# A change to a kernel

A Trainium2 kernel in raw Bass. Each change is traced through the code before it is run; then its result is given, and at the end why.

## The inputs

From the reference program:

~~~python
D_MODEL = 1024
BATCH = 1
SEQ = 1024
DEPTH = 2
SSM_HEADS = 16
SSM_HEAD_DIM = 64
SSM_INNER = SSM_HEADS * SSM_HEAD_DIM
SSM_GROUPS = 2
SSM_STATE = 128
SSM_CONV = 5
SSM_CHUNK = 128
SSM_XBC = SSM_INNER + 2 * SSM_GROUPS * SSM_STATE
POOL_WIDTH = D_MODEL
POOL_WINDOWS = (2, 4, 8, 16)
POOL_GROUP = POOL_WIDTH // len(POOL_WINDOWS)
EVEN_IN = SSM_INNER + SSM_XBC + 2 * SSM_HEADS + POOL_WIDTH
EVEN_MIX = SSM_INNER + POOL_WIDTH
ATT_HEADS = 8
ATT_HEAD_DIM = 64
ATT_BLOCK = 128
REL_BUCKETS = 32
REL_MAX_DIST = 128
FF = 2816
FF_CONV = 3
EPS = 1e-6
N_EVEN = (DEPTH + 1) // 2
N_ODD = DEPTH // 2
kernel_name = 'hybrid_ssd_pool_diffattn_encoder'
~~~

The reference program's inputs, by name, type and shape:

~~~text
x: float32 [1, 1024, 1024]
c: float32 [1, 1024]
norm_g: float32 [2, 4, 1024]
w_ada: float32 [2, 1024, 6144]
b_ada: float32 [2, 6144]
e_w_in: float32 [1, 1024, 3616]
e_conv_w: float32 [1, 5, 1536]
e_conv_b: float32 [1, 1536]
e_dt_bias: float32 [1, 2, 16]
e_a_log: float32 [1, 2, 16]
e_d_skip: float32 [1, 16]
e_ssm_norm: float32 [1, 1024]
e_pool_w: float32 [1, 4, 256, 256]
e_pool_scale: float32 [1, 1024]
e_w_out: float32 [1, 2048, 1024]
o_w_qkv: float32 [1, 1024, 3072]
o_lam_q1: float32 [1, 64]
o_lam_k1: float32 [1, 64]
o_lam_q2: float32 [1, 64]
o_lam_k2: float32 [1, 64]
o_subln: float32 [1, 128]
o_w_o: float32 [1, 1024, 1024]
rel_table: float32 [32, 8]
f_w_up: float32 [2, 1024, 5632]
f_conv_w: float32 [2, 3, 2816]
f_conv_b: float32 [2, 2816]
f_w_down: float32 [2, 2816, 1024]
~~~

## The kernel

This version passes the check below. Parts that the changes do not touch are left out, as marked.

~~~python
from contextlib import ExitStack
import numpy as np
import concourse.bass as bass
from concourse import mybir
P = 128
SEQ = 1024
D = 1024
KT = D // P
CH = SEQ // P
HALF = 512
SSM_HEADS, SSM_HEAD_DIM, SSM_GROUPS, SSM_STATE = 16, 64, 2, 128
HPG = SSM_HEADS // SSM_GROUPS
SSM_XBC = 1024 + 2 * SSM_GROUPS * SSM_STATE
POOL_WINDOWS = (2, 4, 8, 16)
ATT_HEADS, ATT_DH = 8, 64
# ... lines 16 to 25 left out
P_BADA, P_C, P_SSMN, P_PSC, P_SUBLN = 0, 96, 104, 112, 120
P_NG, P_CW = 0, 64
P_FCW, P_FCB, P_CB = 0, 66, 110
# ... lines 29 to 33 left out
ADA_PE, ADA_DVE = (0, 1, 2, 4, 6), (3, 5, 7)
ADA_IN_XS = (1, 1, 1, 1, 1, 0, 1, 1, 1, 1, 1, 0)
def build(nc, io, out):
    ctx = ExitStack()
    with ctx:
        base = (nc.sbuf_base + 31) // 32 * 32
        KB = 1024
        def at(name, kb, shape, dt=F32):
            return nc.alloc_sbuf_tensor_at(name, shape, dt, offset=base + int(kb * KB))
# ... lines 43 to 56 left out
        xin = at("x_in", AR, [P, CH, D])
        rows = at("param_rows", AR + 32, [P, 4, P])
        onehot = at("onehot", AR + 34, [32, 2048])
        frow = at("bias_rows", AR + 34, [ATT_HEADS, 2048])
        relt = at("rel_table", AR + 42, [32, ATT_HEADS])
# ... lines 62 to 73 left out
        pool_w = at("pool_w", AR + 33, [P, 8, 256])
        edge = at("pool_edge", AR + 41, [P, 4, 16])
        dt_row = at("dt_rows", AR + 42, [P, SEQ])
        MS = AR + 82
# ... lines 78 to 86 left out
        lamv = at("lam_v", MS + 3.875, [P, 8])
# ... lines 88 to 95 left out
        pG = ctx.enter_context(nc.psum_tensor("psum_gemm", [P, 2, 1024], F32))
        pM = ctx.enter_context(nc.psum_tensor("psum_misc", [P, 2, 1024], F32))
        def scratch(name, shape):
            return nc.dram_tensor(name, shape, F32, kind="Internal").ap()
# ... lines 100 to 112 left out
        s_par, s_xin = sem("params_then_resident_loaded2"), [sem("x_then_resident_loaded0"), sem("x_then_resident_loaded1")]
        s_atl, s_lam, s_f, s_fc, s_fs = (sem("att_tables_then_resident_loaded3"), sem("lambda_steps"), sem("bias_rows_done"),
# ... lines 115 to 118 left out
        s_parT, s_parC = sem("params_transposed"), sem("params_copied")
        s_cs = sem("silu_c_done")
        s_xT, s_xC = sem("x_transposed"), sem("x_copied")
# ... lines 122 to 125 left out
        s_arow, s_arowC = sem("ada_row_done"), sem("ada_row_copied")
        s_sq, s_squ, s_std, s_rs, s_R = sem("squared"), sem("squares_summed"), sem("std_done"), sem("rstd_done"), sem("rstd_rows")
# ... lines 128 to 136 left out
        s_pconst = sem("pool_const_then_ffn_act_saved")
# ... lines 138 to 147 left out
        def load_unit(sp, u0, i, src):
            s, nk = u0 % 2, src.shape[1]
# ... lines 150 to 152 left out
        def split_hi(act, u0, i=0):
# ... lines 154 to 157 left out
            act.activation(w_hi[:, s], w_raw[:, s], ACT.Copy).then_inc(s_hi, 1)
# ... lines 159 to 217 left out
        def rows_pe(pe, e, h=None):
            pe.wait_ge(s_rs, one_b[e] + (h or 0) + 1)
            for c in range(CH) if h is None else half_cols(h):
                last = pe.transpose(pM[:, rows_slot(e), c * P:(c + 1) * P], rs[:, c:c + 1].to_broadcast([P, P]), ident[:])
            last.then_inc(s_R, 1)
        def std_act(act, e, h=None):
            c = slice(0, 8) if h is None else slice(4 * h, 4 * h + 4)
            act.wait_ge(s_squ, one_b[e] + (h or 0) + 1)
            act.activation(std[:, c], pM[:, 1, c], ACT.Sqrt, bias=eps[:, 0:1], scale=1.0 / D).then_inc(s_std, 1)
        def rstd_dve(dve, e, h=None):
            c = slice(0, 8) if h is None else slice(4 * h, 4 * h + 4)
            dve.wait_ge(s_std, one_b[e] + (h or 0) + 1)
# ... lines 230 to 248 left out
        def shift_act(act, e, u):
            act.wait_ge(s_used, u + 2)
            act.activation(cv[:].rearrange("p x b -> p (x b)"), shift_ps(e), ACT.Copy).then_inc(s_cv, 1)
# ... lines 252 to 283 left out
        def residual(who, eng, e, g, a=None, u=None):
# ... lines 285 to 299 left out
            elif who == "act":
                std_act(eng, e)
                if not last:
                    shift_act(eng, e, u)
                    for k in range(KT):
                        eng.wait_ge(s_resV, res_v(e, k))
                        eng.activation(Hf[:, k], X[:, k], ACT.Copy, scale=a(k)).then_inc(s_hf, 1)
# ... lines 307 to 343 left out
        def tail_first_pe(pe, e, u, dst):
            n = e // 2 - 1
            pe.wait_ge(s_wf, 32 * (n + 1))
            for h in range(2):
                c = (LO_H, HI_H)[h]
                pe.wait_ge(s_eva, EVA[e] + TAIL + 2 + 2 * h)
                for k in range(KT):
# ... lines 351 to 356 left out
                    if (h, k) == (0, 2):
                        pe.wait_ge(s_addV, add_v[e + 1])
                        pe.wait_ge(s_std, one_b[e] + 1)
# ... lines 360 to 371 left out
        def x_sums_pe(pe, e, h):
            pe.wait_ge(s_std, one_b[e])
# ... lines 374 to 379 left out
        def tail_act(act, e, u, a):
# ... lines 381 to 385 left out
            def unnormed(k, h):
                c = (LO_H, HI_H)[h]
                act.wait_ge(s_resV, RES[e] + KT * h + k + 1)
                act.activation(Hf[:, k, c], X[:, k, c], ACT.Copy, scale=a(k)).then_inc(s_hf, 1)
# ... lines 390 to 449 left out
                step(k, 0)
            split_lo(dve, u + 1)
            for k in range(KT):
                step(k, 1)
                if k:
                    x_square(k, 0)
                if k >= 3:
                    x_square(k - 2, 1)
            x_square(6, 1)
            x_square(7, 1)
            shift_dve(dve, e)
        def lo_pool(n):
            return 0
        lo_base = [sum(KT - lo_pool(m) for m in range(n)) for n in range(6)]
        def norm(who, eng, e, src, a, b, between=None, after_first=None):
            between = between or (lambda eng: None)
            n = splits[e]
            np = lo_pool(n)
            def lo(k, done):
                eng.wait_ge(s_nh, KT * n + k + 1)
                if b and who == "pool":
                    eng.wait_ge(s_nt, k + 1)
                if b and who == "dve":
                    i = eng.scalar_tensor_tensor(Hl[:, k], O[:, k], b(k), Hh[:, k].bitcast(F32), ALU.add, ALU.subtract)
                else:
                    i = eng.tensor_tensor(Hl[:, k], O[:, k], Hh[:, k].bitcast(F32), ALU.subtract)
                i.then_inc(done, 1)
            if who == "pe":
                if e == 0:
# ... lines 479 to 485 stand in the diff
                std_act(eng, e)
                between(eng)
                for k in range(KT):
                    eng.wait_ge(s_t1, t1_b[e] + k + 1)
                    if e:
                        eng.wait_ge(s_pair, KT * (e // 2 - 1) + k + 1)
                    if b:
                        eng.activation(Hh[:, k], O[:, k], ACT.Identity, bias=b(k)).then_inc(s_nh, 1)
                        if 1 <= k <= np:
                            eng.wait_ge(s_nh, KT * n + k)
                            eng.activation(O[:, k - 1], O[:, k - 1], ACT.Identity, bias=b(k - 1)).then_inc(s_nt, 1)
                    else:
# ... lines 498 to 503 stand in the diff
                for k in scale_dve(eng, e, src, a):
                    if not np and k:
                        lo(k - 1, s_nlV)
                    if k == 1 and after_first:
                        after_first(eng)
                for k in range(np or KT - 1, KT):
                    lo(k, s_nlV)
                eng.wait_ge(s_nlV, lo_base[n + 1])
                if np:
                    eng.wait_ge(s_nlP, np * (n + 1))
            else:
                between(eng)
                for k in range(np):
                    lo(k, s_nlP)
        def normed(pe, e, also=None):
            n = splits[e]
            np = lo_pool(n)
            def wait(k):
                if k < np:
                    pe.wait_ge(s_nlP, np * n + k + 1)
                else:
                    pe.wait_ge(s_nlV, lo_base[n] + k - np + 1)
                if also:
                    also(k)
            return wait
        def a_of(n):
            return lambda k: coef[:, n, k:k + 1]
        def mod_of(layer, which):
            return lambda k: mods[:, layer * 48 + which * 8 + k:layer * 48 + which * 8 + k + 1]
        def ada_owner(b):
            if b < ADA_START:
                return s_adaV, ADA_DVE.index(b) + 1
            return s_adaV, len(ADA_DVE) + b - ADA_START + 1
# ... lines 537 to 564 left out
        def ada_pe(pe, b):
            pe.wait_ge(*ada_owner(b))
            if b >= ADA_END:
                r = b - ADA_END
                pe.matmul(pG[0:NR, 0, 512:768], pick[:, NR - 1 - r:2 * NR - 1 - r], ada_part(b), start=(r == 0),
                          stop=(b == ADA_ALL - 1), skip_group_check=True).then_inc(s_red, 1)
                return
            if b >= ADA_START:
                r = b - ADA_START
                pe.matmul(pM[0:NR, 1, 512:768], pick[:, NR - 1 - r:2 * NR - 1 - r], ada_r[b % 2][:], start=(r == 0),
                          stop=(r == NR - 1), skip_group_check=True).then_inc(s_red, 1)
                return
            for m in range(2):
                last = pe.matmul(pM[:, 1, 512 + 2 * b + m:513 + 2 * b + m], ada_part(b)[:, m * P:(m + 1) * P],
                                 ones[:, 0:1], start=True, stop=True)
            last.then_inc(s_red, 1)
        def ada_load(sp, b):
            if b >= ADA_START + 2:
                sp.wait_ge(*ada_owner(b - 2))
            l, c = divmod(b * 256, 6 * D)
            sp.dma_start(ada_w[:, b % 2], unit_src(io["w_ada"][l], 0, 8, c, 256)).then_inc(s_adaL[b % 2], 16)
        w_in = io["e_w_in"][0]
        w_out = io["e_w_out"][0]
        def pool_tile(j):
            return 2 * (3 - j // 2) + j % 2
        def in_cols(u):
            if u < U_U:
                return 1024 + SSM_XBC + 32 - P
            if u < U_XS:
                return 1024 + SSM_XBC + 32 + pool_tile(u - U_U) * P
            if u < U_Z:
                return 1024 + (u - U_XS) * P
            return (u - U_Z) * P
        def ada_of(u):
            if u < U_U:
                return []
            if u < U_XS:
                return [ADA_START + u - U_U - 2] if u >= U_U + 2 else []
            if u < U_Z:
                b = ADA_XS + sum(ADA_IN_XS[:u - U_XS])
                return list(range(b, b + ADA_IN_XS[u - U_XS]))
            if u - U_Z < 5:
                return [ADA_Z + 2 * (u - U_Z), ADA_Z + 2 * (u - U_Z) + 1]
# ... lines 608 to 644 stand in the diff
                if u + 3 < U_OUTB:
# ... lines 646 to 651 stand in the diff
                    q = (u + 1 - U_XS) // 6 * 4
                    sp.dma_start(x_dram[q:q + 4].rearrange("k p s -> p k s"), X[:, q:q + 4]).then_inc(s_xsp, 16)
            stream_rest(sp)
        def stream_rest(sp):
            def pairs(u0, n, src):
                with sp.Fori(0, n // 2) as i:
                    for s in range(2):
                        load_unit(sp, u0 + s, i, src(2 * i + s))
            pairs(U_OUTB + 2, 6, lambda j: unit_src(w_out, 8, 8, (j + 2) * P, P))
            pairs(U_OUTA, 8, lambda j: unit_src(w_out, 0, 8, j * P, P))
            ffn_stream(sp, 0, U_FFN0)
            wq = io["o_w_qkv"][0]
            ge(sp, s_wl, RING)
            for v in range(3 * ATT_HEADS):
                if v == 2:
                    ge(sp, s_pp, RING - 1)
                    load_first(sp, 4, U_ATT, [unit_src(wq, 0, 8, c * P, P) for c in (8, 0)])
                if v == 4:
                    sp.wait_ge(s_resV, res_v(4, KT - 1))
                    sp.dma_start(x_dram.rearrange("k p s -> p k s"), X[:]).then_inc(s_xsp, 16)
                h, j = v // 3, v % 3
                load_unit(sp, U_ATT + v, 0, unit_src(wq, 0, 8, (h + 8 * (1, 0, 2)[j]) * P, P))
            for j in range(8):
                if j == 4:
                    sp.wait_ge(s_xsp, X_BACK + 16)
                    sp.wait_ge(s_ol, 2 * KT)
                    sp.dma_start(X[:], x_dram.rearrange("k p s -> p k s")).then_inc(s_xsp, 16)
                load_unit(sp, U_WO + j, 0, unit_src(io["o_w_o"][0], 0, 8, j * P, P))
            ffn_stream(sp, 1, U_FFN1)
        def ffn_stream(sp, layer, u0):
            L = layer
            wu, wd = io["f_w_up"][L], io["f_w_down"][L]
# ... lines 684 to 730 left out
            for x in range(RING):
# ... lines 732 to 753 left out
                        load_piece(m)
                for r in range(4, 44):
                    if r not in range(22, 26) and res_step(r - 4) == x:
                        load_resident(r)
                if x == 135:
                    ge(sp, s_xf, 48 * L + 16)
                    ge(sp, s_pp, RING * L + 7 * 17 + 3)
                    n = KT if L else 4
                    sp.dma_start(X[:, 0:n], x_dram[0:n].rearrange("k p s -> p k s")).then_inc(s_xf, 16)
                m = x - RING_UP
                for n, step in enumerate(LATE_AT):
                    if not L and m == step:
                        late_load(sp, ADA_END + n)
                if not L and m == LATE_END:
                    ge(sp, s_red, ADA_ALL + 1)
                    sp.dma_start(X[:, 4:KT], x_dram[4:KT].rearrange("k p s -> p k s")).then_inc(s_xf, 16)
                if x == 150:
                    for r in range(22, 26):
                        load_resident(r)
        def setup_pool(pool):
            pool.memset(ident[:], 0.0).then_inc(s_ident, 1)
            pool.memset(ones[:], 1.0).then_inc(s_ident, 1)
            pool.memset(eps[:], EPS).then_inc(s_ident, 1)
            pool.memset(pick[:], 0.0).then_inc(s_ident, 1)
            pool.wait_ge(s_ident, 4)
            pool.memset(pick[:, NR - 1:NR], 1.0).then_inc(s_ident, 1)
            pool.affine_select(out=ident[:], in_=ident[:], compare_op=ALU.not_equal, fill=1.0, base=0,
                               pattern=[[-1, P]], channel_multiplier=1).then_inc(s_ident, 1)
            pool.wait_ge(s_fc, 4)
# ... lines 783 to 790 stand in the diff
                if j % 4 == 0:
                    pe.wait_ge(s_xin[j // 4], 16)
                if j >= 2:
                    pe.wait_ge(s_xC, j - 1)
                for c in range(CH):
                    last = pe.transpose(pG[:, j % 2, c * P:(c + 1) * P], xin[:, c, j * P:(j + 1) * P], ident[:])
                last.then_inc(s_xT, 1)
                if j == 3:
                    pe.wait_ge(s_par, 16 * 11)
# ... lines 800 to 823 stand in the diff
                    act.activation(cs_c[:], par[:, 0, P_C:P_C + 8], ACT.Silu).then_inc(s_cs, 1)
                act.wait_ge(s_xC, k + 1)
# ... lines 826 to 834 stand in the diff
            def copies(j0, j1):
                for j in range(j0, j1):
                    dve.wait_ge(s_xT, j + 1)
                    dve.tensor_copy(X[:, j], pG[:, j % 2]).then_inc(s_xC, 1)
            copies(0, 4)
            dve.wait_ge(s_parT, 1)
            for t in range(4):
                dve.tensor_copy(par[:, t, 0:PR[t]], pM[:, 0, t * P:t * P + PR[t]]).then_inc(s_parC, 1)
            copies(4, KT)
            dve.wait_ge(s_atl, 96)
            lv = lamv[0:64, 0:4].rearrange("p (a b) -> p a b", b=2)
            dve.tensor_tensor(lamv[0:64, 4:6], lv[:, :, 0], lv[:, :, 1], ALU.mult).then_inc(s_lam, 1)
            for k in range(1, KT):
                if k >= 2:
                    dve.wait_ge(s_addV, k - 1)
                add_squares(dve, 0, 0, k, s_addV)
            dve.wait_ge(s_lexp, 1)
            dve.scalar_tensor_tensor(nlam[:, 0:1], nlam[:, 2:3], -LAM_INIT, nlam[:, 1:2], ALU.add, ALU.subtract
                                     ).then_inc(s_lam, 1)
            dve.wait_ge(s_parC, 4)
            dve.tensor_scalar(nlam[:, 4:5], par[:, 0, P_SUBLN:P_SUBLN + 1], 1.0 - LAM_INIT, None, ALU.mult
# ... lines 856 to 866 stand in the diff
            last.then_inc(s_arow, 1)
        def ada_row_act(act, n):
            act.wait_ge(s_arow, max(n + 1, 2))
            act.activation(ada_row[0:1, n * 256:(n + 1) * 256], ada_row_ps(n), ACT.Copy).then_inc(s_arowC, 1)
        def ada_turn_pe(pe, n):
            b = ADA_PE[n]
            pe.wait_ge(s_arowC, n + 1)
            for m in range(2):
                last = pe.matmul(pM[:, 1, 512 + 2 * b + m:513 + 2 * b + m],
                                 ada_row[0:1, n * 256 + m * P:n * 256 + (m + 1) * P], ones[0:1, 0:1], start=True, stop=True,
# ... lines 877 to 896 stand in the diff
            for u in range(2):
                split_lo(dve, u)
            dve.wait_ge(s_red, ADA_START)
            dve.wait_ge(s_parC, 4)
            dve.tensor_tensor(mods[:, 0:16], pM[:, 1, 512:528], par[:, 0, 0:16], ALU.add).then_inc(s_mods, 1)
            dve.wait_ge(s_mods, 1)
            scale_coef(dve, 0, 0)
            dve.wait_ge(s_small, 1)
        def scale_coef(dve, layer, half):
            m = mods[:, layer * 48 + half * 24 + 8:layer * 48 + half * 24 + 16]
            g = par[:, 1, P_NG + layer * 32 + half * 16:P_NG + layer * 32 + half * 16 + 8]
            dve.scalar_tensor_tensor(coef[:, layer * 4 + half * 2], m, 1.0, g, ALU.add, ALU.mult).then_inc(s_small, 1)
        def gate_coef(dve, layer, half):
            m = mods[:, layer * 48 + half * 24 + 16:layer * 48 + half * 24 + 24]
            g = par[:, 1, P_NG + layer * 32 + half * 16 + 8:P_NG + layer * 32 + half * 16 + 16]
            dve.tensor_tensor(coef[:, layer * 4 + half * 2 + 1], m, g, ALU.mult).then_inc(s_small, 1)
        def ev_in_wait(pe, q, i=0):
            if q >= 2:
                pe.wait_ge(s_evin[q % 2], q // 2 + i)
        def inproj_pe(pe):
            def unit(u, hook=None):
                pe.wait_ge(s_lo, u + 1)
                ev_in_wait(pe, u)
                gemm_tile(pe, u, pG[:, u % 2], rh=Hh, rl=Hl, k_wait=hook).then_inc(s_used, 1)
            def pool_product(n):
                pe.wait_ge(s_pg, 2 * (n + 1))
                g = 3 - n
                for m in range(2):
                    for n in range(2):
                        q = 4 * (3 - g) + 2 * m + n
                        if q >= 3:
                            pe.wait_ge(s_ype, q - 2)
                        for k in range(2):
                            last = pe.matmul(pM[:, (q % 3) // 2, (q % 3) % 2 * HALF:(q % 3) % 2 * HALF + HALF],
                                             pool_w[:, 2 * g + k, m * P:(m + 1) * P],
                                             pg[:, k, n * HALF:(n + 1) * HALF], start=(k == 0), stop=(k == 1))
                        last.then_inc(s_ypm, 1)
            def hook_of(u):
                def hook(k):
                    if k == 4:
                        for b in ada_of(u - 2)[0 if U_XS <= u - 2 < U_Z else 1:]:
                            ada_pe(pe, b)
                    if k == 5 and u == U_XS:
                        pool_product(3)
                    if k == 7 and not U_XS <= u - 1 < U_Z:
                        for b in ada_of(u - 1)[:1]:
                            ada_pe(pe, b)
                    if U_Z <= u < U_Z + 4 and k in (2, 6):
                        xs_turn(pe, 2 * (u - U_Z) + k // 6)
                    if u == U_Z + 4 and k == 2:
                        dt_turn(pe)
# ... lines 948 to 954 stand in the diff
            for k in range(KT + PAIR_LAG):
                if k < KT:
# ... lines 957 to 962 stand in the diff
            for u in range(2, U_XS):
                unit(u, hook=hook_of(u))
                if u == 3:
                    pe.wait_ge(s_pconst, 32)
                if u >= 3 and u % 2 == 1:
                    pool_product((u - 3) // 2)
            for u in range(U_XS, U_OUTB):
                unit(u, hook=hook_of(u))
# ... lines 971 to 976 stand in the diff
            def yp_evac(q):
                g, m, n = 3 - q // 4, (q // 2) % 2, q % 2
                act.wait_ge(s_ypm, q + 1)
                t = (ca, tb)[q >= 12]
                if 4 <= q < 12 and n == 0:
                    act.wait_ge(s_yps[m], 16 * (q // 4))
                act.activation(t[:, m, n * HALF:(n + 1) * HALF],
                               pM[:, (q % 3) // 2, (q % 3) % 2 * HALF:(q % 3) % 2 * HALF + HALF], ACT.Copy,
                               scale=par[:, 0, P_PSC + 2 * g + m:P_PSC + 2 * g + m + 1]).then_inc(s_ype, 1)
            act.wait_ge(s_init, 4)
            for j in range(8):
                u = U_U + j
                act.wait_ge(s_used, u + 1)
                split_hi(act, u + 2)
                if j >= 2:
                    act.wait_ge(s_pg, j - 1)
                act.activation(up[:, j % 2, 8:8 + SEQ], pG[:, u % 2], ACT.Copy).then_inc(s_evin[u % 2], 1)
                if u >= 3 and u % 2 == 1:
                    for q in range(4):
                        yp_evac(4 * ((u - 3) // 2) + q)
            for q in range(4):
                yp_evac(12 + q)
            def silu(j):
                act.wait_ge(s_conv, j + 1)
                if j == 4:
                    act.wait_ge(s_dts, 48)
                act.activation(xbc[:, j], ca[:, j % 2], ACT.Silu).then_inc(s_silu, 1)
            for j in range(12):
                u, s = U_XS + j, j % 2
                act.wait_ge(s_used, u + 1)
                split_hi(act, u + 2)
                act.activation(cp[:, s, 2:2 + SEQ], pG[:, u % 2], ACT.Copy).then_inc(s_evin[u % 2], 1)
# ... lines 1009 to 1013 left out
                act.activation(ca[:, s], cp[:, s, 0:SEQ], ACT.Identity, bias=par[:, 2, P_CB + j:P_CB + j + 1],
                               scale=par[:, 1, P_CW + j:P_CW + j + 1]).then_inc(s_tap, 1)
                if j:
                    silu(j - 1)
            for j in range(8):
# ... lines 1019 to 1031 left out
                if j == 7:
                    act.wait_ge(s_cs2, 2)
                    act.activation(T2[0:32, :], pM[0:32, 0], ACT.Copy).then_inc(s_T2h, 1)
# ... lines 1035 to 1037 left out
        def inproj_dve(dve):
# ... lines 1039 to 1045 left out
            dve.wait_ge(s_pconst, 32)
            e = 0
            adds = 0
            for j in range(8):
# ... lines 1050 to 1056 left out
                dve.tensor_tensor(w[:, s, 8:16], w[:, s, 8:16], edge[:, g, 0:8], ALU.mult).then_inc(s_edge, 1)
                dve.tensor_tensor(w[:, s, SEQ:SEQ + 8], w[:, s, SEQ:SEQ + 8], edge[:, g, 8:16], ALU.mult
# ... lines 1059 to 1067 left out
            for j in range(12):
# ... lines 1069 to 1071 left out
                for k in range(1, 5):
                    if k > 1:
                        dve.wait_ge(s_cch, 3 * j + k - 1)
                    dve.scalar_tensor_tensor(ca[:, s], cp[:, s, k:k + SEQ], par[:, 1, P_CW + k * 12 + j:P_CW + k * 12 + j + 1],
# ... lines 1076 to 1095 left out
        def inproj_pool(pool):
# ... lines 1097 to 1100 left out
            for j in range(8):
# ... lines 1102 to 1105 left out
                for lv, (src, dst, off, lo, hi) in enumerate(((up, ta, None, 1, 1040), (ta, tb, 1, 2, 1039),
# ... lines 1107 to 1135 left out
        def load_tiles(pool, dst, dram, n=KT):
            for part, (k0, k1) in enumerate(((0, LOAD_A), (LOAD_A, n))):
# ... lines 1138 to 1171 left out
        def late_load(sp, b):
# ... lines 1173 to 1177 left out
            sp.dma_start(ada_wl[:, b % 2], unit_src(io["w_ada"][l], 0, 8, c, 256)).then_inc(s_late[b % 2], 16)
# ... lines 1179 to 1258 left out
        def ssd_loads(pool):
            pool.wait_ge(s_silu, 12)
            pool.dma_start(dtT[:], dt_dram).then_inc(s_sdl, 16)
            pool.dma_start(dskip[:], io["e_d_skip"].to_broadcast([P, 16])).then_inc(s_sdl, 16)
            pool.dma_start(dtb[:], io["e_dt_bias"].rearrange("a b c -> a (b c)").to_broadcast([P, 32])).then_inc(s_sdl, 16)
            pool.dma_start(alog[:], io["e_a_log"].rearrange("a b c -> a (b c)").to_broadcast([P, 32])).then_inc(s_sdl, 16)
        def ssd_consts(pool):
# ... lines 1266 to 1290 left out
            pool.tensor_copy(T2[64:128, :], mask[64:128, 0, P - 1:P].to_broadcast([64, SEQ])).then_inc(s_sc, 1)
            assert n + 4 == NC_CONST
# ... lines 1293 to 1338 left out
        def xs_copy(act, c):
# ... lines 1340 to 1342 left out
            act.activation(xS[:, c], pM[:, 0], ACT.Copy).then_inc(s_xsc[c % 2], 1)
        def softplus_act(act):
            act.wait_ge(s_sp, 2)
            act.activation(sp_[:, 2], sp_[:, 1], ACT.Exp, scale=-1.0).then_inc(s_spe, 1)
# ... lines 1347 to 1353 left out
        def scores_act(act, g):
            act.wait_ge(s_bt, g + 2)
            act.activation(Gm[:, g], pM[:, 1 - g], ACT.Copy).then_inc(s_gm, 1)
        sp_n = [0]
        def softplus_dve(dve, part):
# ... lines 1359 to 1364 left out
            if part == 0:
                dve.wait_ge(s_bt, 1)
                then(dve.tensor_tensor(v3, pM[:, 1, 0:256].rearrange("p (c h) -> p c h", c=CH),
                                       dtb[:].rearrange("p (o h) -> p o h", o=1).to_broadcast([P, CH, 32]), ALU.add))
# ... lines 1369 to 1382 left out
            na = alog[:].rearrange("p (o h) -> p o h", o=1).to_broadcast([P, CH, 32])
            then(dve.scalar_tensor_tensor(aS[:], dtS[:], -1.0, na, ALU.mult, ALU.mult))
            assert sp_n[0] == 17, sp_n
# ... lines 1386 to 1419 left out
        def diag_pe(pe):
# ... lines 1421 to 1438 left out
            for h in range(SSM_HEADS):
                for d in range(2):
# ... lines 1441 to 1445 left out
                    for n in range(2):
                        pe.matmul(diff(d)[:, n * HALF:(n + 1) * HALF], selR[:, hd:hd + 1].to_broadcast([P, P]),
                                  T2[:, n * HALF:(n + 1) * HALF], start=True, stop=False)
                    for n in range(2):
                        pick = pickR[:].rearrange("p (c h) -> p c h", h=8)[:, 4 * n:4 * n + 4, h % 8:h % 8 + 1]
                        pe.matmul(diff(d)[:, n * HALF:(n + 1) * HALF], csbT[:, 2 * d + h // 8],
                                  pick.to_broadcast([P, 4, P]), start=False, stop=False)
                    for n in range(2):
                        last = pe.matmul(diff(d)[:, n * HALF:(n + 1) * HALF], identR[:],
                                         maskR[:, d:d + 1].to_broadcast([P, 4, P]), start=False, stop=True)
# ... lines 1456 to 1479 left out
        def diag_pool(pool):
            pool.wait_ge(s_used, U_OUTB)
            load_tiles(pool, yp_in, yp_dram)
            pool.wait_ge(s_fs, 16)
            skew = bass.AP(tensor=f_dram.tensor, offset=P - 1, ap=[[2048, ATT_HEADS], [-1, P], [1, STRIP]])
            pool.dma_start(skew_dram, skew).then_inc(s_fs, 16)
# ... lines 1486 to 1511 left out
        def heads_of(t, c, d):
            return t[:, c, 16 * d:16 * d + 16].rearrange("p (h o) -> p h o", o=1).to_broadcast([P, 16, 64])
# ... lines 1514 to 1555 left out
        def off_act(act):
            for k in range(KT):
# ... lines 1558 to 1561 left out
                act.activation(Hh[:, k], yp_in[:, k], ACT.Copy).then_inc(s_oh, 1)
            for j in range(8):
# ... lines 1564 to 1567 left out
                act.activation(acc_o[:], outb_ps(j), ACT.Copy).then_inc(s_evb, 1)
# ... lines 1569 to 1632 left out
        def ssm_norm(k):
            return par[:, 0, P_SSMN + k:P_SSMN + k + 1]
# ... lines 1635 to 1679 left out
        def outa_act(act):
            act.wait_ge(s_used, U_OUTA)
            for k in range(KT):
                act.wait_ge(s_yz, k + 1)
                act.activation(Hh[:, k], O[:, k], ACT.Copy, scale=ssm_norm(k)).then_inc(s_nh, 1)
# ... lines 1685 to 1691 left out
            act.activation(row_f[:], pM[:, 1], ACT.Copy).then_inc(s_rowc, 1)
# ... lines 1693 to 1761 left out
        def unit_end(u):
            return RING_UP + max(m for m, piece in enumerate(PIECES) if piece[0] == u)
# ... lines 1764 to 1781 left out
        T1h, T1l, T2h, T2l = (at(n, 8 * i, [P, 4, HALF], F32R) for i, n in enumerate(("t1_hi", "t1_lo", "t2_hi", "t2_lo")))
# ... lines 1783 to 1788 left out
        res_x = [at(f"res_{16 + n}", o, [P, 2, HALF], F32R) for n, o in enumerate((AR + 28, AR + 32, 108, 116, 104, 112))]
# ... lines 1790 to 1803 left out
        s_gl, s_pl, s_rl, s_as = s_adaL, s_adaF, [*s_xin, s_par, s_atl], s_pconst
        START = {id(s): n for s, n in ((s_wh, 32), (s_wl, 16), (s_pp, 16), (s_cb, 16), (s_mul, 16), (s_th, 2), (s_rh, 4),
                                       (s_s1, 4), (s_c11, 8), (s_tr, 7), (s_tlV, 7), (s_rlV, 7), (s_dev, 7), (s_ps, 7),
                                       (s_tlO, 7), (s_rlP, 14), (s_t3, 20), (s_as, 32), (s_par, 176), (s_atl, 96), *((s, 224) for s in s_gl),
                                       (s_late[0], 15), (s_late[1], 14), *((s, 16) for s in (*s_pl, *s_xin)))}
# ... lines 1809 to 1824 left out
        def ring_hi(act, L, idx):
# ... lines 1826 to 1837 left out
            act.activation(Ah[:, idx % 7, 0:src.shape[1]], src, ACT.Copy).then_inc(s_wh, 1)
        def ring_lo(dve, L, idx):
            src = ring_src(L, idx)
            n = src.shape[1]
# ... lines 1842 to 1858 left out
        def res_hi(act, L, r):
            res_free(act, L, r)
            ge(act, s_rl[r % 4], 16 * (11 * L + r // 4 + 1))
            act.activation(resident(r % 22)[0], res_raw[:, r % 4], ACT.Copy).then_inc(s_rh, 1)
# ... lines 1863 to 1869 left out
        def x_turn(pe, n):
# ... lines 1871 to 1874 left out
            if n >= 2:
                ge(pe, s_xC, KT + n - 1)
# ... lines 1877 to 1879 left out
        def x_copy(act, n):
            ge(act, s_xT, KT + n + 1)
            act.activation(x_t[:, n], pG[:, n % 2].rearrange("p (c q) -> p c q", c=CH), ACT.Copy).then_inc(s_xC, 1)
        def gate_row_pe(pe):
            ge(pe, s_xC, 2 * KT)
            for k in range(KT):
                last = pe.matmul(pG[:, 0, k * P:(k + 1) * P], coef[:, 7, k:k + 1].to_broadcast([P, P]), ident[:],
# ... lines 1887 to 1890 left out
        def ffn_pe(pe, L, u0):
# ... lines 1892 to 1899 left out
            def product(idx, bank, right, ks, start, stop):
                slot = idx % 7
                ge(pe, s_wl, RING * L + idx + 1)
                for n, k in enumerate(ks):
# ... lines 1904 to 1956 left out
            for m, (u, q) in enumerate(PIECES):
# ... lines 1958 to 1973 left out
                if not L and m - 4 in LATE:
                    ada_pe(pe, ADA_END + LATE.index(m - 4))
# ... lines 1976 to 1983 left out
        def ffn_first_act(act, L, u0):
            ge(act, s_init, 10 + 4 * L)
            ge(act, s_pair, KT * (2 * L + 1))
            act.activation(gp[:, 1:1 + SEQ], pG[:, 0], ACT.Copy).then_inc(s_gev, 1)
            act.activation(v_raw[:], pG[:, 1], ACT.Copy).then_inc(s_raw, 1)
        def ffn_act(act, L, u0):
            b = mod_of(L, 3)
            def gate(t):
# ... lines 1992 to 1994 left out
                act.activation(gate_in(t)[:, 1:1 + SEQ], pG[:, 0], ACT.Copy).then_inc(s_gev, 1)
            def value(t):
# ... lines 1997 to 1999 left out
                act.activation(val[:], pG[:, 1], ACT.Copy).then_inc(s_vev, 1)
# ... lines 2001 to 2010 left out
            act.activation(T1h[:], O[:, 0:4, HI_], ACT.Copy).then_inc(s_th, 1)
# ... lines 2012 to 2028 left out
            act.activation(T4h, O[:, 4:8, LO_], ACT.Copy).then_inc(s_th, 1)
# ... lines 2030 to 2032 left out
            for x in range(RING):
                p, i = divmod(x, 7)
                g = PAIRS * L + p
                if x < RING_UP and i == 0:
# ... lines 2037 to 2039 left out
                    act.activation(s1_t[:], BANKS["a"], ACT.Copy).then_inc(s_s1, 1)
                if x < RING_UP and i == 4:
                    ge(act, s_pp, RING * L + x + 1)
                    act.activation(gp[:, 1:1 + HALF], BANKS["a"], ACT.Copy).then_inc(s_c11, 1)
# ... lines 2044 to 2055 left out
                if L and s == 47:
                    ge(act, s_R, one_b[8] + 1)
                    ge(act, s_as, 16 * 44)
                    act.activation(g_row[:], pG[:, 0], ACT.Copy).then_inc(s_raw, 1)
# ... lines 2060 to 2062 left out
                for k in range(KT):
# ... lines 2064 to 2066 left out
                    if L:
                        act.activation(pG[:, 0], O[:, k], ACT.Square, accum_out=ss[:, k:k + 1]).then_inc(s_sq, 1)
                        ge(act, s_sq, sq_b[8] + k + 1)
                        act.activation(std[:, k:k + 1], ss[:, k:k + 1], ACT.Sqrt, bias=eps[:, 0:1], scale=1.0 / D
                                       ).then_inc(s_std, 1)
# ... lines 2072 to 2081 left out
        def ffn_dve(dve, L, u0):
            b = mod_of(L, 3)
            cw = par[:, 2 + L, :]
            def conv_first_tap(t):
# ... lines 2086 to 2089 left out
                dve.tensor_scalar(out[:], src[:, 0:SEQ], cw[:, P_FCW + t:P_FCW + t + 1], par[:, 2, P_FCB + n:P_FCB + n + 1],
                                  ALU.mult, ALU.add).then_inc(s_fch, 1)
            def conv_rest(t):
# ... lines 2093 to 2095 left out
                dve.scalar_tensor_tensor(out[:], src[:, 1:1 + SEQ], cw[:, P_FCW + 22 + t:P_FCW + 23 + t], out[:],
                                         ALU.mult, ALU.add).then_inc(s_fch, 1)
                ge(dve, s_fch, 2 * n + 2)
                dve.scalar_tensor_tensor(out[:], src[:, 2:2 + SEQ], cw[:, P_FCW + 44 + t:P_FCW + 45 + t], out[:],
# ... lines 2100 to 2224 left out
        def finish(dve, c):
            ge(dve, s_dev, 16 + 8 + c + 1)
            if c == 0:
                ge(dve, s_raw, 5)
                ge(dve, s_xC, 2 * KT)
# ... lines 2230 to 2232 left out
            ge(dve, s_std, one_b[8] + c + 1)
# ... lines 2234 to 2259 left out
        qk = [[at(f"{n}{x}_{i}", (AR, 0)[i] + 4 * j, [P, SEQ], F32R)
               for j, (n, x) in enumerate((("q_", "hi"), ("q_", "lo"), ("k_", "hi"), ("k_", "lo")))] for i in range(2)]
# ... lines 2262 to 2327 left out
        def att_first_act(act):
            act.wait_ge(s_pair, 2 * KT)
            for j in range(2):
                act.activation(t_kq[j][:], pG[:, 1 - j], ACT.Copy, scale=(1.0, -ATT_DH ** -0.5)[j]).then_inc(s_raw, 1)
# ... lines 2332 to 2340 left out
        def att_pe(pe):
# ... lines 2342 to 2360 left out
            def scores(g):
# ... lines 2362 to 2368 left out
                for n in range(2):
                    for x, (q, k) in enumerate(((qh, kh), (ql, kh), (qh, kl))):
# ... lines 2371 to 2440 left out
        def att_act(act):
            def kq_hi(h, j, n):
                group_done(act, h, j, n)
                c = slice(n * HALF, (n + 1) * HALF)
                act.activation(qk[h % 2][(2, 0)[j]][:, c], bank(h, j, n), ACT.Copy, scale=(1.0, -ATT_DH ** -0.5)[j]
                               ).then_inc(s_kqh, 1)
            def v_copy(h, n):
# ... lines 2448 to 2452 left out
                act.activation(v_t[:, n * HALF:(n + 1) * HALF], bank(h, 2, n), ACT.Copy).then_inc(s_vt, 1)
# ... lines 2454 to 2456 left out
            def probs(g):
                s8 = g % 8
                for m in range(2):
                    act.wait_ge(s_add, 2 * g + m + 1)
                    t = E0[:, g % 3] if m == 0 else E1[:, g % 2]
                    act.activation(t, t, ACT.Exp, bias=mn[:, s8, m:m + 1], scale=-1.0, accum_out=sums[:, s8, m:m + 1]
                                   ).then_inc(s_pe, 1)
            def a_hi(g):
# ... lines 2465 to 2467 left out
                act.activation(aT[:, g % 2, 0], pG[:, 1].rearrange("p (c q) -> p c q", c=CH), ACT.Copy).then_inc(s_aTh, 1)
            def o_part(g):
# ... lines 2470 to 2473 left out
                act.activation(o_p[:, i], pG[:, 0, 256 * i + P:256 * i + 2 * P], ACT.Copy, scale=inv[:, g % 8, 0:1]
# ... lines 2475 to 2479 left out
            def o_std(h):
                act.wait_ge(s_osq, CH * (h + 1))
                act.activation(o_sd[:, h % 2], o_ss[:, h % 2], ACT.Sqrt, bias=eps[:, 0:1], scale=1.0 / P).then_inc(s_osd, 1)
            def v_hi(h):
                act.wait_ge(s_vT, h + 1)
                act.activation(v_hl[:, h % 2, :, 0], pG[:, 1].rearrange("p (c e) -> p c e", c=CH), ACT.Copy
                               ).then_inc(s_vh, 1)
            def o_copy(h):
                act.wait_ge(s_oT, h + 1)
                act.activation(v_t[:], pG[:, 1], ACT.Copy, scale=nlam[:, 4:5]).then_inc(s_oe, 1)
# ... lines 2490 to 2531 left out
        def o_hi(act, k):
            act.wait_ge(s_ord[k == 6], 16)
            act.activation(Hh[:, k], o_raw[:, k], ACT.Copy).then_inc(s_oh, 1)
        def att_dve(dve):
# ... lines 2536 to 2541 left out
            def add_bias(g):
                h, b = g // CH, g % CH
                for m in range(2):
# ... lines 2545 to 2552 left out
                    dve.tensor_tensor_reduce(out=t, in0=pM[:, m],
                                             in1=strip[h % 2][:, (CH - 1 - b) * P:(CH - 1 - b) * P + SEQ], scale=1.0,
# ... lines 2555 to 2625 left out
        def att_pool(pool):
# ... lines 2627 to 2630 left out
            pool.wait_ge(s_fs, 32)
# ... lines 2632 to 2634 left out
            for h in range(ATT_HEADS):
                pool.wait_ge(s_ors, h + 1)
                pool.tensor_tensor(o_t[:, h % 2], o_t[:, h % 2],
                                   o_rs[:, h % 2].rearrange("p (c o) -> p c o", o=1).to_broadcast([P, CH, P]), ALU.mult
# ... lines 2639 to 2672 left out
        def wo_act(act):
            act.wait_ge(s_oT, ATT_HEADS)
            act.activation(Hh[:, LAST], pG[:, 1], ACT.Copy, scale=nlam[:, 4:5]).then_inc(s_oh, 1)
# ... lines 2676 to 2755 left out
_INS = ['x', 'c', 'norm_g', 'w_ada', 'b_ada', 'e_w_in', 'e_conv_w', 'e_conv_b', 'e_dt_bias', 'e_a_log', 'e_d_skip',
        'e_ssm_norm', 'e_pool_w', 'e_pool_scale', 'e_w_out', 'o_w_qkv', 'o_lam_q1', 'o_lam_k1', 'o_lam_q2',
        'o_lam_k2', 'o_subln', 'o_w_o', 'rel_table', 'f_w_up', 'f_conv_w', 'f_conv_b', 'f_w_down']
def shape_tables():
# ... lines 2760 to 2764 left out
    onehot = (np.arange(32)[:, None] == bucket[None, :]).astype(np.float32)
    edge = np.zeros((4, 16), np.float32)
    pos = np.concatenate([np.arange(8), np.arange(SEQ - 8, SEQ)])
    for g, w in enumerate(POOL_WINDOWS):
        lo, hi = np.clip(pos - w // 2, 0, SEQ), np.clip(pos - w // 2 + w, 0, SEQ)
        edge[g] = w / (hi - lo).astype(np.float32)
    return {"bucket_onehot": onehot, "pool_edge": edge}
def kernel(**inputs):
# ... lines 2773 to 2775 left out
    arrays, io = {}, {}
    for name, a in [(n, inputs[n]) for n in _INS] + list(shape_tables().items()):
        a = np.ascontiguousarray(a)
        arrays[f"in_{name}"] = a
        io[name] = nc.dram_tensor(f"in_{name}", a.shape, mybir.dt.from_np(a.dtype), kind="ExternalInput").ap()
    out = nc.dram_tensor("out_0", (1, SEQ, D), F32, kind="ExternalOutput").ap()
    build(nc, io, out)
    r = _run(nc, [arrays], core_ids=[0])
    return r.results[0]["out_0"]
~~~

## The check

Each version is built for the chip and then run in the instruction-level simulator with its race detector on. The run must end, and the outputs must be finite and agree with the reference within bounds. A version can fail by a data race, a semaphore race, a deadlock, NaN or inf, wrong values, a read of memory that it has not written, or a refusal by the build. The simulator fills memory that was never written with NaN and refuses most reads of bytes that still belong to an earlier tile.

## Change 1, to the kernel above

~~~diff
--- before.py
+++ after.py
@@ -479,7 +479,6 @@
                     rows_pe(eng, e)
                 between(eng)
                 if e == 0:
-                    eng.wait_ge(s_fc, 4)
                     for _ in range(4):
                         eng.matmul(pG[:, 1, HALF:], X[:, 0, 0:P], X[:, 0, 0:HALF], start=True, stop=True)
             elif who == "act":
@@ -498,6 +497,8 @@
                         eng.activation(Hh[:, k], O[:, k], ACT.Copy).then_inc(s_nh, 1)
                     if k == 0 and after_first:
                         after_first(eng)
+                    if e == 0 and k >= 3 and k % 2:
+                        bias_act(eng, (k - 3) // 2)
             elif who == "dve":
                 rstd_dve(eng, e)
                 between(eng)
@@ -608,37 +609,14 @@
             return [ADA_Z + 10 + u - U_Z - 5] if u < U_OUTB - 1 else []
         block = ctx.enter_context(nc.Block())
         def sp_program(sp):
-            n_par = 0
-            def prow(tile, r0, ap):
-                nonlocal n_par
-                sp.dma_start(rows[r0:r0 + ap.shape[0], tile, :], ap).then_inc(s_par, 16)
-                n_par += 1
-            prow(0, P_BADA, io["b_ada"].rearrange("l (r c) -> (l r) c", c=P))
-            prow(0, P_C, io["c"].rearrange("a (r c) -> (a r) c", c=P))
-            prow(0, P_SSMN, io["e_ssm_norm"].rearrange("a (r c) -> (a r) c", c=P))
-            prow(0, P_PSC, io["e_pool_scale"].rearrange("a (r c) -> (a r) c", c=P))
-            prow(0, P_SUBLN, io["o_subln"])
-            prow(1, P_NG, io["norm_g"].rearrange("l j (r c) -> (l j r) c", c=P))
-            prow(1, P_CW, io["e_conv_w"][0].rearrange("j (r c) -> (j r) c", c=P))
-            prow(2, P_FCW, io["f_conv_w"][0].rearrange("j (r c) -> (j r) c", c=P))
-            prow(2, P_FCB, io["f_conv_b"].rearrange("l (r c) -> (l r) c", c=P))
-            prow(2, P_CB, io["e_conv_b"].rearrange("a (r c) -> (a r) c", c=P))
-            prow(3, P_FCW, io["f_conv_w"][1].rearrange("j (r c) -> (j r) c", c=P))
-            assert n_par == 11
-            sp.dma_start(onehot[:], io["bucket_onehot"]).then_inc(s_atl, 16)
-            sp.dma_start(relt[:], io["rel_table"]).then_inc(s_atl, 16)
-            for n, nm in enumerate(("o_lam_q1", "o_lam_k1", "o_lam_q2", "o_lam_k2")):
-                sp.dma_start(lamv[0:64, n:n + 1], io[nm].rearrange("a (d o) -> (a d) o", o=1)).then_inc(s_atl, 16)
-            sp.wait_ge(s_xin[1], 16)
+            for n in range(2):
+                sp.dma_start(xin[:, :, n * HALF:(n + 1) * HALF],
+                             io["x"][0].rearrange("(c p) d -> p c d", p=P)[:, :, n * HALF:(n + 1) * HALF]
+                             ).then_inc(s_xin[n], 16)
             for n in range(ADA_START // 2):
                 sp.dma_start(ada_w0[:, n], unit_src(io["w_ada"][0], 0, 8, n * 512, 512)).then_inc(s_adaF[n], 16)
             for u in range(2):
                 load_unit(sp, u, 0, unit_src(w_in, 0, 8, in_cols(u), P))
-            sp.wait_ge(s_xC, KT)
-            sp.wait_ge(s_fs, 16)
-            sp.dma_start(pool_w[:], io["e_pool_w"][0].rearrange("g (k p) d -> p (g k) d", p=P)).then_inc(s_pconst, 16)
-            sp.dma_start(edge[:], io["pool_edge"].rearrange("(o g) e -> o g e", o=1).to_broadcast([P, 4, 16])
-                         ).then_inc(s_pconst, 16)
             load_unit(sp, 2, 0, unit_src(w_in, 0, 8, in_cols(2), P))
             sp.wait_ge(s_nlV, KT)
             for u in range(0, U_OUTB):
@@ -646,6 +624,12 @@
                     load_unit(sp, u + 3, 0, unit_src(w_in, 0, 8, in_cols(u + 3), P))
                 elif u + 3 < U_OUTB + 2:
                     load_unit(sp, u + 3, 0, unit_src(w_out, 8, 8, (u + 3 - U_OUTB) * P, P))
+                if u == 0:
+                    sp.wait_ge(s_fs, 16)
+                    sp.dma_start(pool_w[:], io["e_pool_w"][0].rearrange("g (k p) d -> p (g k) d", p=P)
+                                 ).then_inc(s_pconst, 16)
+                    sp.dma_start(edge[:], io["pool_edge"].rearrange("(o g) e -> o g e", o=1).to_broadcast([P, 4, 16])
+                                 ).then_inc(s_pconst, 16)
                 for b in ada_of(u + 1) if u + 1 < U_OUTB else ():
                     ada_load(sp, b)
                 if U_XS <= u + 1 < U_Z and not ADA_IN_XS[u + 1 - U_XS]:
@@ -783,8 +767,17 @@
             pool.dma_start(f_dram, frow[:]).then_inc(s_fs, 16)
             pool.wait_ge(s_small, 1)
         PR = (121, 124, 122, 66)
-        def bias_ps(n):
-            return (pG[0:8, 1], pM[0:8, 0])[n // 2][:, (n % 2) * HALF:(n % 2) * HALF + HALF]
+        bias_ps = pM[0:8, 1, 0:HALF]
+        def bias_pe(pe, n):
+            if n:
+                pe.wait_ge(s_fc, n)
+            else:
+                pe.wait_ge(s_atl, 96)
+                pe.wait_ge(s_std, 1)
+            pe.matmul(bias_ps, relt[:], onehot[:, n * HALF:(n + 1) * HALF], start=True, stop=True).then_inc(s_f, 1)
+        def bias_act(act, n):
+            act.wait_ge(s_f, n + 2)
+            act.activation(frow[:, n * HALF:(n + 1) * HALF], bias_ps, ACT.Copy, scale=-1.0).then_inc(s_fc, 1)
         def setup_pe(pe):
             pe.wait_ge(s_ident, 6)
             for j in range(KT):
@@ -800,24 +793,38 @@
                     for t in range(4):
                         last = pe.transpose(pM[:, 0, t * P:t * P + PR[t]], rows[0:PR[t], t, :], ident[0:PR[t], 0:PR[t]])
                     last.then_inc(s_parT, 1)
+            pe.wait_ge(s_xC, KT - 1)
+            pe.wait_ge(s_cs, 1)
+            for n in range(2):
+                ada_row_pe(pe, n)
             pe.wait_ge(s_lam, 1)
             pe.matmul(pM[:, 1, 768:770], ones[0:64, :], lamv[0:64, 4:6], start=True, stop=True).then_inc(s_f, 1)
-            pe.wait_ge(s_atl, 96)
-            pe.wait_ge(s_xC, KT)
-            pe.wait_ge(s_parC, 4)
-            for n in range(4):
-                pe.matmul(bias_ps(n), relt[:], onehot[:, n * HALF:(n + 1) * HALF], start=True, stop=True).then_inc(s_f, 1)
-            pe.wait_ge(s_cs, 1)
-            for n in range(3):
-                ada_row_pe(pe, n)
+            ada_row_pe(pe, 2)
             pe.wait_ge(s_addV, KT - 1)
             sums_pe(pe, O[:, 0])
-            pe.wait_ge(s_fc, 4)
+            ada_row_pe(pe, 3)
         def setup_act(act):
-            for n in range(2):
-                act.dma_start(xin[:, :, n * HALF:(n + 1) * HALF],
-                              io["x"][0].rearrange("(c p) d -> p c d", p=P)[:, :, n * HALF:(n + 1) * HALF]
-                              ).then_inc(s_xin[n], 16)
+            n_par = 0
+            def prow(tile, r0, ap):
+                nonlocal n_par
+                act.dma_start(rows[r0:r0 + ap.shape[0], tile, :], ap).then_inc(s_par, 16)
+                n_par += 1
+            prow(0, P_BADA, io["b_ada"].rearrange("l (r c) -> (l r) c", c=P))
+            prow(0, P_C, io["c"].rearrange("a (r c) -> (a r) c", c=P))
+            prow(0, P_SSMN, io["e_ssm_norm"].rearrange("a (r c) -> (a r) c", c=P))
+            prow(0, P_PSC, io["e_pool_scale"].rearrange("a (r c) -> (a r) c", c=P))
+            prow(0, P_SUBLN, io["o_subln"])
+            prow(1, P_NG, io["norm_g"].rearrange("l j (r c) -> (l j r) c", c=P))
+            prow(1, P_CW, io["e_conv_w"][0].rearrange("j (r c) -> (j r) c", c=P))
+            prow(2, P_FCW, io["f_conv_w"][0].rearrange("j (r c) -> (j r) c", c=P))
+            prow(2, P_FCB, io["f_conv_b"].rearrange("l (r c) -> (l r) c", c=P))
+            prow(2, P_CB, io["e_conv_b"].rearrange("a (r c) -> (a r) c", c=P))
+            prow(3, P_FCW, io["f_conv_w"][1].rearrange("j (r c) -> (j r) c", c=P))
+            assert n_par == 11
+            act.dma_start(onehot[:], io["bucket_onehot"]).then_inc(s_atl, 16)
+            act.dma_start(relt[:], io["rel_table"]).then_inc(s_atl, 16)
+            for n, nm in enumerate(("o_lam_q1", "o_lam_k1", "o_lam_q2", "o_lam_k2")):
+                act.dma_start(lamv[0:64, n:n + 1], io[nm].rearrange("a (d o) -> (a d) o", o=1)).then_inc(s_atl, 16)
             for k in range(KT):
                 if k == 4:
                     act.wait_ge(s_parC, 4)
@@ -826,9 +833,6 @@
                 act.activation(O[:, k], X[:, k], ACT.Square).then_inc(s_sq, 1)
             act.wait_ge(s_f, 1)
             act.activation(nlam[:, 1:3], pM[:, 1, 768:770], ACT.Exp).then_inc(s_lexp, 1)
-            for n in range(4):
-                act.wait_ge(s_f, n + 2)
-                act.activation(frow[:, n * HALF:(n + 1) * HALF], bias_ps(n), ACT.Copy, scale=-1.0).then_inc(s_fc, 1)
             for n in range(3):
                 ada_row_act(act, n)
         def setup_dve(dve):
@@ -856,11 +860,11 @@
                               ).then_inc(s_lam, 1)
             ada_dve(dve, ADA_DVE[0])
         def ada_row_ps(n):
-            return pG[0:1, 0, (0, 256, 512, 768, 0)[n]:(256, 512, 768, 1024, 256)[n]]
+            return pG[0:1, n // 3, (0, 256, 512, 0, 512)[n]:(256, 512, 768, 256, 768)[n]]
         def ada_row_pe(pe, n):
             w = ada_src(pe, ADA_PE[n])
-            if n >= 3:
-                pe.wait_ge(s_arowC, 3)
+            if n == 3:
+                pe.wait_ge(s_xC, KT)
             for k in range(KT):
                 last = pe.matmul(ada_row_ps(n), cs_c[:, k:k + 1], w[:, k], start=(k == 0), stop=(k == KT - 1),
                                  skip_group_check=True)
@@ -877,20 +881,19 @@
                                  skip_group_check=True)
             last.then_inc(s_red, 1)
         def ada_first_pe(pe):
-            ada_row_pe(pe, 3)
             for n in range(3):
                 ada_turn_pe(pe, n)
+            ada_pe(pe, ADA_DVE[0])
             ada_row_pe(pe, 4)
-            ada_pe(pe, ADA_DVE[0])
             ada_turn_pe(pe, 3)
             ada_pe(pe, ADA_DVE[1])
+            ada_pe(pe, ADA_DVE[2])
             ada_turn_pe(pe, 4)
-            ada_pe(pe, ADA_DVE[2])
         def first_split_act(act):
             ada_row_act(act, 3)
-            ada_row_act(act, 4)
             split_hi(act, 0)
             split_hi(act, 1)
+            ada_row_act(act, 4)
         def first_mods_dve(dve):
             ada_dve(dve, ADA_DVE[1])
             ada_dve(dve, ADA_DVE[2])
@@ -948,7 +951,6 @@
                     if u == U_Z + 6 and k == 5:
                         cumsum_pe(pe)
                 return hook
-            pe.wait_ge(s_fc, 4)
             for q in range(2):
                 pe.wait_ge(s_lo, q + 1)
                 ev_in_wait(pe, q)
@@ -957,6 +959,8 @@
                     last = gemm_tile(pe, 0, pG[:, 0], rh=Hh, rl=Hl, k_wait=normed(pe, 0), ks=(k,))
                     if k == KT - 1:
                         last.then_inc(s_used, 1)
+                    if k % 2:
+                        bias_pe(pe, k // 2)
                 if k >= PAIR_LAG:
                     last = gemm_tile(pe, 1, pG[:, 1], rh=Hh, rl=Hl, k_wait=hook_of(1), ks=(k - PAIR_LAG,))
             last.then_inc(s_used, 1)
@@ -971,6 +975,7 @@
             for b in ada_of(U_OUTB - 2)[1:]:
                 ada_pe(pe, b)
         def inproj_act(act):
+            bias_act(act, 3)
             act.wait_ge(s_used, 1)
             act.activation(dt_row[96:128, :], pG[96:128, 0, :], ACT.Copy).then_inc(s_evin[0], 1)
             split_hi(act, 2)
~~~

### Trace

1. Hunks in order.
- Norm, PE: the `s_fc` 4 wait before four warm-up matmuls into `pG[:, 1, HALF:]` goes.
- Norm, ACT: `bias_act` 0, 1, 2 at k = 3, 5, 7.
- `sp_program`: parameter and table DMAs leave, `xin` DMAs enter. The waits on `s_xin[1]` and `s_xC` go. `pool_w` and `edge` move to u == 0 behind `s_fs` 16.
- Bias products use one bank, `pM[0:8, 1, 0:HALF]`.
- `setup_pe`: ada rows 0 and 1, lambda, row 2, sums, row 3. The waits on `s_parC` and `s_fc` go; the `s_atl` wait moves into `bias_pe`.
- `setup_act`: issues the 11 + 6 small DMAs; bias copies leave.
- `ada_row_ps`: rows 0, 1, 2 in `pG` slot 0; rows 3, 4 in slot 1.
- `ada_first_pe` and `first_split_act` are reordered.
- `inproj_pe`: `s_fc` wait goes, `bias_pe(k // 2)` enters at odd k. `inproj_act` begins with `bias_act(3)`.

2. Could the ada rows hit undrained x transposes? Transposes use `pG[:, j % 2]`. Slot 0 is last used by j = 6, and `pe.wait_ge(s_xC, KT - 1)` (7) means copies 0..6 are done. Slot 1 is last used by j = 7; row 3 has `pe.wait_ge(s_xC, KT)`. Row 4 follows in PE order. Covered.

3. Banks of the rows. Row 0 is columns 0:256 and row 1 256:512, both in slot 0's first bank; row 2 is in its second. Row 3 is slot 1's first bank, row 4 its second. Can ACT read row 0 while PE writes row 1? `act.wait_ge(s_arow, max(n + 1, 2))` demands 2 for n = 0, so both are finished. Row 2 runs during reads of another bank. Row 1's start flag clears row 0's written bits, but row 0 has no further accumulation. Row 3 against reads of rows 0..2, and row 4 against the read of row 3, are different banks.

4. Warm-ups write slot 1's second bank, where row 4 lives. The call naming `between` is left out; `ada_first_pe` and `first_split_act` fit it. The last item of `ada_first_pe` is `ada_turn_pe(pe, 4)`, which waits `s_arowC` 5, so ACT has read row 4 before the warm-ups. No bias product is left in `pG`, so the lost `s_fc` wait had nothing else to guard. Unit 0's gemm into slot 0 comes after turns 0..2; unit 1's after turns 3 and 4.

5. Setup cycle? `s_cs` comes from ACT at k = 4 after `s_parC` 4, which DVE gives after `s_parT`, which PE gives at j = 3. PE then needs `s_lam` 1, which DVE gives after `copies(4, KT)` and `s_atl` 96; none of that needs rows 0 or 1. Lambda gives `s_f` 1, then ACT's Exp, then row copies. `s_lexp` is needed only by DVE after all its squares. No cycle.

6. `ada_first_pe`: turns want `s_arowC` 1, 2, 3; then `ada_pe(3)`, row 4, turn 3 (`s_arowC` 4), `ada_pe(5)`, `ada_pe(7)`, turn 4 (5). ACT gives row 3, splits 0 and 1, row 4. The splits need loads that SP issues without a norm wait. `s_red` still reaches 8; the DVE products 3 and 5 still make counts 4 and 6, so a hidden count wait on them would keep its meaning. `mods` is written at `ADA_START`, 8, the earlier number of five turns plus three products.

7. Lambda's columns 768:770 share a bank with the turn columns 512 and up. Could PE write while ACT runs Exp? Turn 0 waits on `s_arowC` 1, raised by an ACT instruction behind Exp in its strict FIFO. Sums sit in the other bank, `pM[:, 1, 0:8]`.

8. Bias bank. `bias_pe(0)` waits `s_atl` 96 and `s_std` 1, so the sums in that bank have been read by `std_act`. `bias_pe(n)` waits `s_fc` n, so copy n-1 is finished; `bias_act(n)` waits `s_f` n + 2. With lambda as 1, the values are 2, 3, 4, 5. `rows_pe` writes 1024 columns before the ada turns; had it been slot 1, the turns would destroy its columns, so it must be slot 0. Later ada products use 512:768, another bank.

9. Does the interleaving deadlock? ACT at k = 3 has written Hh[3], then waits `s_f` 2. PE gives that after k = 1, needing `s_nlV` 2: DVE `lo(1)`, which needs `s_nh` 2. Met. At k = 5 ACT wants `s_f` 3, PE after k = 3: `s_nlV` 4 and `s_fc` 1, both met. At k = 7 it wants `s_f` 4 from PE k = 5. Last: PE k = 7 needs `lo(7)` with `s_nh` 8, already raised before `bias_act(2)`, then `s_fc` 3; `bias_act(3)` is first in `inproj_act`. Unit 1's hook at k = 4, 7 has empty lists. Closed.

10. Does `bias_pe` upset the gemm? Its result is not assigned to `last`, so `last.then_inc(s_used, 1)` still lands on unit 1. Its start flag clears only its own `pM` bank.

11. SBUF: `onehot` and `frow` are at AR + 34..42, `pool_w` at AR + 33..41, `edge` at AR + 41, `rows` at AR + 32..34. Copy n overwrites `onehot` slice n on partitions 0..7 only after product n read it. `pool_w` waits `s_fs` 16, which follows `s_fc` 4, hence all four bias products and the earlier row transposes. `dt_row` is written on partitions 96..127, `relt` is on 0..31. Other tiles' offsets are left out; pool-stage buffers live beside `pool_w` and cannot share its bytes. Norm writes were never ordered behind the `frow` DMA, so an overlap there would already have raced.

12. Pool waits `s_fc` 4 longer. Its printed work before that is constants; DVE's stage waits `s_pconst` 32, PE at u == 3 likewise. SP reaches it after `s_nlV` 8 and `load_unit` 3, whose slot belonged to unit 1, split in the first phase. Its wait line is left out. ACT waits `s_init` only after `bias_act(3)`. No loop shows.

13. First reuse of the bias bank: `pool_product(0)`, q = 2, `pM[:, 1, 0:512]`. PE has waited `s_pconst` 32, which follows `s_fs` 16 and so `s_fc` 4. Ordered.

14. Lost `s_parC` wait: the next slot 0 writer is `rows_pe` after `s_rs` 1, and `s_cs` already implies `s_parC` 4. Lost `s_xin[1]` wait: it only said the input had landed, which frees no buffer. The moved DMAs use ACT's hardware queue, which is legal, and consumers wait for full totals, 176 and 96. Row 4 reads `ada_w0` later than split 0 now, but DVE's reads of `ada_w0` already ran beside those splits.

15. Forecast: no fault is found. The riskiest access is the bias product in the bank of the sums and of pool product q = 2; `pe.wait_ge(s_std, 1)` and the `s_pconst` chain close it. Unseen offsets leave some doubt.

Verdict before the run: it passes the check (chance of passing: 85 in 100).

### Result

The version passed the check. It also gave the right result on a Trainium2 chip.

## Why change 1 passed

A near version failed with a data race:

~~~text
PsumBankConflict: PSUM bank conflict (core 0): Activation READ(psum_gemm) and the earlier PE WRITE(psum_gemm) both use PSUM bank 1, partitions 0-31, and nothing orders them: the earlier instruction is PE instruction #103 and engine Activation is only synchronized with PE instructions through #93.
Prior Instruction I-1593 :  PE Matmult out=[dt.float32@psum_gemm_set+768:[[2048, 1], [1, 256]]] in=[dt.float32@ada_w_first_68_set+8704:[[16384, 128], [1, 256]], dt.float32@silu_c_83_set+1:[[8, 128], [1, 1]]] start_tensor_calc=False stop_tensor_calc=False tile_size=(128, 32) tile_position=(0, 0) 
[cut]
~~~

From that version to this one:

~~~diff
--- before.py
+++ after.py
@@ -861,9 +861,9 @@
             ada_dve(dve, ADA_DVE[0])
         def ada_row_ps(n):
-            return pG[0:1, 0, (0, 256, 512, 768, 0)[n]:(256, 512, 768, 1024, 256)[n]]
+            return pG[0:1, n // 3, (0, 256, 512, 0, 512)[n]:(256, 512, 768, 256, 768)[n]]
         def ada_row_pe(pe, n):
             w = ada_src(pe, ADA_PE[n])
-            if n == 4:
-                pe.wait_ge(s_arowC, 3)
+            if n == 3:
+                pe.wait_ge(s_xC, KT)
             for k in range(KT):
                 last = pe.matmul(ada_row_ps(n), cs_c[:, k:k + 1], w[:, k], start=(k == 0), stop=(k == KT - 1),
~~~

The riskiest place is ada row 3, which PE now issues at the end of `setup_pe` with no wait for the row copies. ACT may still be copying row 2 from `pG` slot 0, columns 512:768.

The deciding rule is the Trainium skill's PSUM rule, which the checker's message also applies: two engines must not touch one bank and quadrant at once, even at disjoint columns.

In the near version row 3 was `pG[0:1, 0, 768:1024]`, and only `n == 4` waited on `s_arowC`. The message names an ACT read of `psum_gemm` bank 1 against a PE matmul at `psum_gemm_set+768`, width 256. That write is row 3. The read's instruction is cut from the message, but the code leaves only the copy of row 2: rows 0, 1 and 4 of that version lie in bank 0, and the copy of row 3 waits for row 3's own count on `s_arow`.

This version returns `pG[0:1, n // 3, ...]`, so rows 0 and 1 use bank 0, row 2 bank 1, row 3 bank 2 and row 4 bank 3. Row 3 then shares no bank with a pending row read. Its new bank last held the x transpose of j = 7, and `pe.wait_ge(s_xC, KT)` orders the copy of that before the write.

The earlier passing kernel also put row 3 at 768:1024, but `if n >= 3: pe.wait_ge(s_arowC, 3)` protected it.

The trace in hindsight. The forecast was right. Step 3 decided it by separating row 3 from the reads of rows 0 to 2 by bank; step 2 supplied the `s_xC` order for slot 1. Step 4's placement of `between`, step 8's slot for `rows_pe`, the buffer offsets in step 11 and the wait line in step 12 rested on left-out lines or inference. The simulator pass settles those doubts for the checker, and the correct chip result shows no harm in that run.

To carry over. When a PSUM product is moved ahead of the wait that guarded it, list by bank, not by column, every read that another engine may still have pending. If the product moves to a new bank instead, find the wait covering that bank's previous reader.
